# A change to a kernel

A Trainium2 kernel in raw Bass. Each change is traced through the code before it is run; then its result is given, and at the end why.

## The inputs

From the reference program:

~~~python
D_MODEL = 1024
BATCH = 1
SEQ = 256
DEPTH = 2
CHUNK = 64
EPS = 1e-6
GMLP_BLOCK = 128
A_HEADS = 4
A_WIDTH = D_MODEL // 2
A_HEAD_DIM = A_WIDTH // A_HEADS
POOL_WINDOWS = (2, 4, 8, 16)
B_GROUPS = len(POOL_WINDOWS)
B_WIDTH = D_MODEL // 2
B_GROUP_DIM = B_WIDTH // B_GROUPS
AB_IN_WIDTH = 2 * A_WIDTH + B_WIDTH
AB_OUT_WIDTH = A_WIDTH + B_WIDTH
RWKV_HEAD_DIM = 64
RWKV_HEADS = D_MODEL // RWKV_HEAD_DIM
DECAY_RANK = max(32, round(1.8 * D_MODEL ** 0.5 / 32) * 32)
AAA_RANK = max(32, round(1.8 * D_MODEL ** 0.5 / 32) * 32)
MV_RANK = max(32, round(1.3 * D_MODEL ** 0.5 / 32) * 32)
GATE_RANK = max(32, round(0.6 * D_MODEL ** 0.8 / 32) * 32)
GN_EPS = 64e-5
FFN_HIDDEN = ((8 * D_MODEL // 3 + 255) // 256) * 256
N_EVEN = (DEPTH + 1) // 2
N_ODD = DEPTH // 2
DEPTH_2 = 1
CONV_DIM = 1024
CONV_KERNEL = 31
N_HEADS = 8
QK_NOPE_DIM = 128
QK_ROPE_DIM = 64
V_HEAD_DIM = 128
Q_LORA_RANK = 384
KV_LORA_RANK = 256
ROPE_THETA = 10000.0
Q_BLOCK = 128
N_BRANCHES = 2
def setup_inputs(seed=0):
    out = dict(first_inputs(seed))
    for name, value in second_inputs(seed + 1).items():
        if name != "x":
            out[name + "_2"] = value
    return out
def setup_inputs(seed=0):
    import zlib
    import numpy as np
    out = dict(_drawn_inputs(seed))
    spreads = {}
    factors = {'ffn_norm': 2.889,
     'final_norm': 2.98,
     'sgu_gain': 6.13,
     'rwkv_w1': 8.0,
     'rwkv_w2': 8.0,
     'rwkv_a0': 3.2,
     'rwkv_a1': 3.386,
     'rwkv_a2': 3.439,
     'rwkv_k_k': 3.658,
     'rwkv_ln_w': 3.125,
     'rwkv_ln_b': 6.662,
     'b_ada_2': 3.875,
     'g_pre_mix_2': 7.677,
     'g_post_mix_2': 28.172,
     'g_pre_mlp_2': 24.687,
     'g_post_mlp_2': 30.048,
     'conv_b_2': 64.0,
     'conv_norm_g_2': 44.976,
     'conv_norm_b_2': 200.0,
     'q_norm_g_2': 8.0,
     'kv_norm_g_2': 8.0}
    for name, (base, spread) in spreads.items():
        noise = np.random.default_rng([zlib.crc32(name.encode()), seed]).standard_normal(out[name].shape)
        drawn = base * np.exp(spread * noise) if base else spread * noise
        out[name] = __import__('jax').numpy.asarray(drawn.astype(out[name].dtype))
    for name, factor in factors.items():
        out[name] = (out[name] * factor).astype(out[name].dtype)
    return out
~~~

## The kernel

This version passes the check below. Parts that the changes do not touch are left out, as marked.

~~~python
from contextlib import ExitStack
import numpy as np
import concourse.bass as bass
from concourse import mybir
F32 = mybir.dt.float32
F32R = mybir.dt.float32r
I32 = mybir.dt.int32
ACT = mybir.ActivationFunctionType
ALU = mybir.AluOpType
AX_X = mybir.AxisListType.X
P = 128
D = 1024
# ... lines 13 to 33 left out
SLOT = 2048
# ... lines 35 to 50 left out
    MI[_n] = MCH
    MCH += _w
MFREQ = MCH + 2
NMASK = MFREQ + 32
def constants():
    a = np.arange(P)
    r, c = a[:, None], a[None, :]
    same = (r // CH) == (c // CH)
    j, i = r % CH, np.arange(CH)[None, :]
    near = (j // 16) == (i // 16)
    m = {
        "ident": r == c,
        "unit": j == i,
        "diag_ts": (i < j) & near,
        "off_ts": (i < j) & ~near,
        "diag_st": (j < i) & near,
        "strict_st": j < i,
        "upto_st": j <= i,
        "near": near,
        "incl_st": (r <= c) & same,
    }
    out = np.zeros((P, NMASK), np.float32)
    assert MI["causal"] == MI["zero"] + P
    for n, v in m.items():
        out[:, MI[n]:MI[n] + v.shape[1]] = v
    out[:, MI["causal"]:MI["causal"] + P] = np.where(c <= r, 0.0, -1e30)
    out[:, MCH:MCH + 2] = (r // CH) == np.arange(2)[None, :]
    freq = 1.0 / (np.float32(10000.0) ** (np.arange(0, ROPE, 2, dtype=np.float32) / np.float32(ROPE)))
    out[:, MFREQ:MFREQ + 32] = freq.astype(np.float32)[None, :]
    out[:, MEPS] = EPS
    pool = np.zeros((P, 3, 4, P), np.float32)
    for g, w in enumerate(WINDOWS):
        inside = (r <= c) & (r > c - w)
        pool[:, 0, g] = np.where(inside, 1.0 / np.minimum(c + 1, w), 0.0) - (r == c)
        pool[:, 1, g] = np.where(inside, 1.0 / w, 0.0) - (r == c)
        pool[:, 2, g] = np.where(r - P > c - w, 1.0 / w, 0.0)
    return out, pool.reshape(P, 12 * P).astype(np.float32)
SHARED = {
    "ff_act": (("ffn0.act", 22), ("ffn1.act", 22), ("mlp.act", 16)),
    "ff_mT": (("ffn0.mT", 12), ("ffn1.mT", 12), ("mlp.mT", 16)),
    "ff_h": (("ffn0.h", 12), ("ffn1.h", 12), ("mlp.h", 16)),
    "ff_gh": (("ffn0.gh", 12), ("ffn1.gh", 12), ("mlp.gh", 16)),
    "ff_gl": (("ffn0.gl", 12), ("ffn1.gl", 12), ("mlp.gl", 16)),
    "dma_1": (("conv_rows", 16), ("wkv.a0", 128), ("fin_vec", 16)),
    "dma_2": (("more_masks", 16), ("wkv.a1", 128), ("post_vec", 32)),
    "dma_3": (("x_loaded", 16), ("near_stored", 32)),
    "dma_4": (("sgu_w", 16), ("near_loaded", 32)),
# ... lines 98 to 104 stand in the diff
    "pe_3": (("mix0.T", 4), ("ffn1.T", 4)),
    "pe_4": (("spatial", 2),),
    "pe_5": (("pooled_T", 2), ("pre.T", 4)),
    "pe_6": (("yb_T", 2),),
    "pe_7": (("ya_T", 2), ("u_T", 4)),
    "pe_8": (("ffn0.T", 4), ("lq.T", 3)),
    "pe_9": (("mix1.T", 4), ("ro_T", 3)),
    "pe_10": (("rank_T", 4), ("at.s", 8)),
    "pe_11": (("logit", 8), ("at.T", 8)),
    "pe_12": (("cum", 1), ("conv_mm", 8)),
    "pe_18": (("ffn0.out", 4), ("ffn1.out", 4), ("ukv.k", 1), ("out.t", 4), ("mlp.out", 3)),
    "pe_13": (("rk_T", 2), ("pc_T", 1), ("at.o", 8)),
    "pe_14": (("wkv.T", 8), ("cmean", 1)),
    "pe_15": (("wkv.gram_b", 4), ("cvar", 1)),
    "pe_16": (("wkv.gram_ts", 4), ("ym.T", 4)),
    "pe_17": (("wkv.gram_k", 4), ("pre2.T", 4)),
    "act_1": (("mix0.sq", 1), ("gn_sq", 4), ("pre2.std", 2)),
    "act_2": (("mix0.std", 1), ("gn_std", 4), ("pre2.xh", 4)),
    "act_3": (("mix0.xh", 8), ("wkv.r2a", 4), ("rw.xh", 4), ("post2.sq", 4)),
    "act_4": (("u_ready", 2), ("ffn1.sq", 1), ("post2.std", 2)),
    "act_5": (("v_ready", 2), ("wkv.r4a", 4), ("ffn1.std", 1)),
    "act_6": (("v_std", 1), ("ffn1.xh", 8)),
    "act_7": (("zb_ready", 2), ("wkv.done", 4), ("fin.sq", 2)),
    "act_8": (("ab.yh", 4), ("fin.std", 2)),
    "act_9": (("ab.xh", 2), ("pre.sq", 2), ("fin.root", 1)),
    "act_10": (("in0.hi", 2), ("ffn0.sq", 1), ("pre.std", 2)),
    "act_11": (("ffn0.std", 1), ("pre.xh", 4), ("fin.h", 2)),
    "act_12": (("ffn0.xh", 8), ("k_xh", 1), ("pre.hA", 8), ("sincos", 1)),
    "act_13": (("c_act", 1), ("rw_mu", 1), ("glu.half", 1), ("glu_s", 8)),
    "act_14": (("mix1.sq", 2), ("rkg", 2), ("lat", 4)),
    "act_15": (("mix1.std", 2), ("u_put", 4)),
    "act_16": (("mix1.hA", 8), ("lat_std", 1)),
    "act_17": (("rk", 2), ("rank", 3), ("gatev", 8)),
    "act_18": (("sig", 4), ("lq.xh", 5)),
    "act_19": (("rate", 4), ("qn", 4)),
    "act_20": (("rkv.xh", 6), ("vt", 4)),
    "act_21": (("rkv", 12), ("at.pT", 8)),
    "act_22": (("kk_sq", 1), ("lat_n", 4), ("qraw", 2)),
    "act_23": (("kk_norm", 1), ("kn", 4)),
    "act_24": (("cum_read", 4), ("lat_ss", 4), ("ro_put", 3)),
    "act_25": (("exps", 4), ("at.p", 16)),
    "act_26": (("pc", 1), ("at.e", 16)),
    "act_27": (("wkv.ar", 4), ("at.xh", 8)),
    "act_28": (("wkv.bka", 2), ("conv_pe", 2)),
    "act_29": (("wkv.gkvc", 4), ("csq", 2)),
    "act_30": (("cv_std", 1),),
    "act_31": (("cv_act", 8), ("post2.a", 2)),
    "act_32": (("wkv.r1c", 4), ("cv.xh", 4), ("pre2.hA", 8)),
# ... lines 153 to 203 left out
def B(name):
    return BASE.get(name, 0)
IN_ORDER = (1, 2, 0)
OUT_ORDER = ((1, 1), (0, 1), (0, 0), (1, 0))
O_ORDER = ((0, 0), (1, 0), (0, 1), (1, 1))
class Plan:
    def __init__(self):
        self.uses, self.loads, self.next = [0, 0, 0], [0, 0, 0], 2
        self.order, self.at = [], {}
        self.spared = [0, 0, 0]
    def block(self, name, width=SLOT, dmas=1, slot=None, spare=False):
# ... lines 215 to 217 left out
        self.at[name] = (s, self.uses[s], self.loads[s], width)
# ... lines 219 to 222 left out
        self.at[name] = (list(self.uses), list(self.loads))
# ... lines 224 to 230 left out
def make_plan():
# ... lines 232 to 242 left out
    for (n, k), s, dmas in zip(O_ORDER, (2, 0, 1, 2), (1, 1, 8, 1)):
# ... lines 244 to 267 left out
def build(nc, A, masks_d, pool_d, out):
    plan = make_plan()
    ctx = ExitStack()
    with ctx:
# ... lines 272 to 274 left out
        def S(name):
            name = HOME.get(name, name)
            if name not in sems:
                sems[name] = ctx.enter_context(nc.semaphore(name.replace(".", "_")))
            return sems[name]
        raw = sb("raw", [P, 3, SLOT])
# ... lines 281 to 283 left out
        wh, wh_plain = rounded("wh", [P, 3, SLOT])
        wl, wl_plain = rounded("wl", [P, 3, SLOT])
# ... lines 286 to 292 left out
        spare = [[nc.alloc_sbuf_tensor_at(f"spare{n}{part}", [P, SLOT], F32R, offset=wide_at + 4 * 2048 * SPARE_AT[n][part])
# ... lines 294 to 302 left out
        ones = sb("ones", [P, P])
# ... lines 304 to 357 left out
        hi_ready = [S(f"hi_ready{i}") for i in range(3)]
        lo_ready = [S(f"lo_ready{i}") for i in range(3)]
        w_used = [S(f"w_used{i}") for i in range(3)]
        def f32(ap):
            return ap.bitcast(F32)
        def used(eng, name):
            s, use, _, _ = plan.at[name]
# ... lines 365 to 373 left out
        def sources(name):
            s, _, _, width = plan.at[name]
# ... lines 376 to 403 left out
        def ada_raw(l, k, n):
            i, third = (7, 3)[k % 2], (2, 9)[l]
            return W(i, n * D, D) if n < 2 else W(third, (k % 2) * D, D)
# ... lines 407 to 409 left out
        def _(sp):
            def load_block(name):
                s, use, _, _ = plan.at[name]
                if name == ("o",) + O_ORDER[0]:
                    recurrence_loads()
                if name[0] == "o" and name[1:] != O_ORDER[-1]:
# ... lines 416 to 422 left out
            def in_place(name):
                s, use, _, _ = plan.at[name]
                sp.wait_ge(w_used[s], use)
                sp.dma_start(wl_plain[:, s * SLOT:(s + 1) * SLOT].rearrange("p (a n) -> p a n", a=4), kblock(SRC["o"], name[1] * 512, 512, name[2]))\
                  .then_inc(raw_loaded[s], 16)
            def recurrence_loads():
                used(sp, ("v", 0, 1))
                sp.dma_start(G2(wl_plain)[:, 0:D], A["rwkv_g2"][0][0:P, :]).then_inc(S("g2"), 16)
                sp.dma_start(G2(wl_plain)[0:GRANK - P, D:2 * D], A["rwkv_g2"][0][P:GRANK, :]).then_inc(S("g2"), 16)
                sp.dma_start(LN(wh_plain)[:, 0:D], A["rwkv_ln_w"][0].partition_broadcast(P)).then_inc(S("ln_vec"), 16)
                sp.dma_start(LN(wh_plain)[:, D:2 * D], A["rwkv_ln_b"][0].partition_broadcast(P)).then_inc(S("ln_vec"), 16)
                in_place(("o",) + O_ORDER[0])
                in_place(("o",) + O_ORDER[1])
# ... lines 436 to 443 left out
                s, use, _, _ = plan.at["o", *O_ORDER[2]]
                sp.wait_ge(w_used[s], use)
                for a, step in enumerate(("gkv", "mt", "r1", "m2")):
                    r0, n0 = O_ORDER[2][1] * 512 + a * P, O_ORDER[2][0] * 512
                    for i in range(2):
                        sp.wait_ge(S("wkv." + step), B("wkv." + step) + 3 + i)
                        c0 = s * SLOT + a * 512 + i * 256
                        sp.dma_start(wl_plain[:, c0:c0 + 256], SRC["o"][r0:r0 + P, n0 + i * 256:n0 + (i + 1) * 256]).then_inc(raw_loaded[s], 16)
            def near_in(hh):
                if hh == 0:
                    sp.wait_ge(S("near_rows"), B("near_rows") + 4)
# ... lines 455 to 497 left out
            def load_ffn(l):
                uses, _ = plan.at[f"ffn{l}"]
# ... lines 500 to 543 left out
            def load_mlp():
                uses, _ = plan.at["mlp"]
# ... lines 546 to 599 left out
        def _(pool):
            nc.gpsimd.memset(ones[:, :], 1.0).then_inc(S("ones"), 1)
            pool.wait_ge(S("ones"), B("ones") + 1)
            nc.gpsimd.memset(lowr[64:65, 0:2 * SEQ], 1.0).then_inc(S("lowr_one"), 1)
            pool.wait_ge(S("lowr_one"), B("lowr_one") + 1)
            nc.gpsimd.memset(near_u[:, :], 0.0).then_inc(S("near_zero"), 1)
            pool.wait_ge(S("near_zero"), B("near_zero") + 1)
            nc.gpsimd.memset(near_u[:, :].rearrange("p (i c) -> p i c", c=17)[:, :, 0:1], 1.0).then_inc(S("near_unit"), 1)
            pool.wait_ge(S("near_unit"), B("near_unit") + 1)
            pool.wait_ge(S("wst"), B("wst") + 1)
            pool.wait_ge(S("lowr_one"), B("lowr_one") + 1)
# ... lines 611 to 624 left out
                        .then_inc(S(name + "_tree"), 16)
                pool.wait_ge(S(name + "_tree"), B(name + "_tree") + 160)
            pool.wait_ge(S("wst_masked"), B("wst_masked") + 1)
            pool.wait_ge(S("ada_step"), ADA_STEPS * KT)
            partition_sums(ada_md, wide[:, 0:3 * D], "ada", ADA_PARTS[0:3])
            for n, m_ in enumerate(ADA_PARTS[0:3]):
                columns_in(ada_md, n, m_, "(k p) -> p k")
            vv = W3(6, NT)
            pool.wait_ge(S("scaled"), B("scaled") + 16)
            pool.wait_ge(S("rkv"), B("rkv") + 12)
            def by_head(ap):
                return ap.rearrange("p (h c) -> p h c", c=HD)
            tmps = WKV_TMP(W, raw, xh_plain)
            def near_rows(g):
                blocks = tmps[g]["xt"].rearrange("p (y u b c) -> p y u b c", y=2, u=4, b=4)
                pairs = tmps[g]["xt"].rearrange("p (u n) -> p u n", u=8)
                rows = NEAR_ROWS(W, g // 2).rearrange("p (y g u c) -> p y g u c", y=2, g=2, u=4)[:, :, g % 2]
                pool.wait_ge(S("wkv.nc"), B("wkv.nc") + g + 1)
                nc.gpsimd.tensor_tensor(pairs[:, :, 0:32], pairs[:, :, 0:32], pairs[:, :, 32:64], ALU.add).then_inc(S("near_rows"), 1)
                pool.wait_ge(S("near_rows"), B("near_rows") + 2 * g + 1)
                nc.gpsimd.tensor_tensor(rows, blocks[:, :, :, 0, :], blocks[:, :, :, 1, :], ALU.add).then_inc(S("near_rows"), 1)
            for hh in range(2):
                o, n0 = slice(512 * hh, 512 * hh + 512), B("fold") + 4 * hh
                for t in range(NT):
                    b0 = t * RH + 8 * hh
                    nc.gpsimd.tensor_tensor(by_head(BTERM(W, side, gh_plain, gl_plain, hh, t)), by_head(vv[:, t, o]),
                                            bon[:, b0:b0 + 8].unsqueeze(2).to_broadcast([P, 8, HD]), ALU.mult).then_inc(S("fold"), 1)
                pool.wait_ge(S("ln_vec"), B("ln_vec") + 32)
                for t in range(NT):
                    bt = BTERM(W, side, gh_plain, gl_plain, hh, t)
                    pool.wait_ge(S("fold"), n0 + 1 + t)
                    nc.gpsimd.tensor_tensor(bt, bt, LN(wh_plain)[:, D + 512 * hh:D + 512 * hh + 512], ALU.add).then_inc(S("fold"), 1)
                if hh == 0:
                    near_rows(0)
                    near_rows(1)
            near_rows(2)
            near_rows(3)
            for hh in range(2):
                o, n0 = slice(512 * hh, 512 * hh + 512), B("fold") + 8 + 4 * hh
                pool.wait_ge(S("gate_out"), B("gate_out") + 2 * (hh + 1))
                if hh == 0:
                    pool.wait_ge(S("wkv.y1"), B("wkv.y1") + 2)
                for t in range(NT):
                    bt = BTERM(W, side, gh_plain, gl_plain, hh, t)
                    pool.wait_ge(S("fold"), n0)
                    nc.gpsimd.tensor_tensor(bt, bt, GATE(xl_plain, hh, t), ALU.mult).then_inc(S("fold"), 1)
                for t in range(NT):
# ... lines 672 to 677 stand in the diff
                pool.wait_ge(S("centred"), B("centred") + 3 + t)
                nc.gpsimd.tensor_tensor(gate, gate, W3(0, NT)[:, t, 512:D], ALU.mult).then_inc(S("fold"), 1)
            pool.wait_ge(S("ada_step"), 2 * ADA_STEPS * KT)
            partition_sums(gate_md, wide[:, 0:3 * D], "gate", ADA_PARTS[3:6])
            for n, m_ in enumerate(ADA_PARTS[3:6]):
                columns_in(gate_md, n, m_, "(p k) -> p k" if n else "(k p) -> p k", "mod_in_2")
            pool.wait_ge(S("gates"), B("gates") + 2)
            for n, m_ in ((1, 2), (2, 5)):
                pool.dma_start(gate_md[0, n * D:(n + 1) * D].rearrange("(p k) -> p k", p=P), modc[:, m_ * KT:(m_ + 1) * KT]).then_inc(S("gate_back"), 16)
            pool.wait_ge(S("gate_back"), B("gate_back") + 32)
            for n, dst in ((1, GB1(W)), (2, side[:, :])):
                pool.dma_start(dst, gate_md[0, n * D:(n + 1) * D].partition_broadcast(P)).then_inc(S("gate_in"), 16)
        @block.tensor
        def _(pe):
            def mm3(o, lh, ll, rh, rl, start, stop):
                pe.matmul(o, lh, rh, start=start, stop=False)
                pe.matmul(o, ll, rh, start=False, stop=False)
                return pe.matmul(o, lh, rl, start=False, stop=stop)
            def tok(t):
                return slice(t * P, (t + 1) * P)
            def spin(bank, n):
                for _ in range(n):
                    pe.matmul(ps[:, bank, 0:P], ident, ident, start=True, stop=True)
            def arrive(name):
                s, use, _, _ = plan.at[name]
                pe.wait_ge(lo_ready[s], use + 1)
                return s
            def half(s, kts, outs, n, start, stop, j0=0, home=None):
                hi, lo = home or (wh[:, s, :], wl[:, s, :])
                for t in range(NT):
                    for j, kt in enumerate(kts):
                        w = slice((j0 + j) * n, (j0 + j + 1) * n)
                        m = mm3(outs[t], xh[:, kt, tok(t)], xl[:, kt, tok(t)], hi[:, w], lo[:, w],
                                start and j == 0, stop and j == len(kts) - 1)
                return m
            def quarter(s, kts, t, o, start, stop, home=None):
                hi, lo = home or (wh[:, s, :], wl[:, s, :])
                for kt in kts:
                    j = kt % 4
                    w = slice(j * 512, (j + 1) * 512)
                    m = mm3(o, xh[:, kt, tok(t)], xl[:, kt, tok(t)], hi[:, w], lo[:, w], start and j == 0, stop and j == 3)
                return m
            def linear(what, xname, n_chunks, xcount=0, n=512, free=None, after=None, by_tile=False, c0=0):
                for c in range(c0, n_chunks):
                    if free:
                        free(c)
                    o = [ps[:, 2 * t + c if by_tile else 2 * (c % 2) + t, 0:n] for t in range(NT)]
# ... lines 725 to 763 left out
            def down_part(s, j, first):
                for t in range(NT):
                    for n in range(2):
                        w = slice(j * D + n * 512, j * D + (n + 1) * 512)
                        m = mm3(ps[:, 2 * t + n, :], gh[:, j, tok(t)], gl[:, j, tok(t)], wh[:, s, w], wl[:, s, w], first and j == 0, False)
                return m
            def last_down(name):
                for t in range(NT):
                    for n in range(2):
                        for j in range(2):
                            w = slice(j * D + n * 512, j * D + (n + 1) * 512)
                            m = mm3(ps[:, 2 * t + n, :], xh[:, j, tok(t)], xl[:, j, tok(t)], wh[:, 0, w], wl[:, 0, w], False, j == 1)
# ... lines 776 to 779 left out
            def ffn_loop(l, added, turned_first):
                f = f"ffn{l}"
                uses, _ = plan.at[f]
# ... lines 783 to 787 left out
                def down_tile(j, t):
                    for n in range(2):
                        w = slice(j * D + n * 512, j * D + (n + 1) * 512)
                        m = mm3(ps[:, 2 * t + n, :], gh[:, j, tok(t)], gl[:, j, tok(t)], wh[:, 2, w], wl[:, 2, w], False, False)
                    return m
                def last_down_part(t, n, j):
                    w = slice(j * D + n * 512, j * D + (n + 1) * 512)
                    return mm3(ps[:, 2 * t + n, :], xh[:, j, tok(t)], xl[:, j, tok(t)], wh[:, 0, w], wl[:, 0, w], False, j == 1)
# ... lines 796 to 853 left out
            def mlp_loop():
                uses, _ = plan.at["mlp"]
                def up(s, use, t, kts=range(KT)):
# ... lines 857 to 859 left out
                    for kt in kts:
                        m = mm3(ps[:, 4 + s, t * FC:(t + 1) * FC], xh[:, kt, tok(t)], xl[:, kt, tok(t)],
                                wh[:, s, kt * FC:(kt + 1) * FC], wl[:, s, kt * FC:(kt + 1) * FC],
# ... lines 863 to 865 left out
                def up_turned(s, use, halves=range(2)):
                    pe.wait_ge(lo_ready[s], uses[s] + use + 1)
                    pe.wait_ge(lo_ready[s], uses[s] + 1)
                    for j in halves:
                        for kt in range(KT):
                            w = slice(kt * FC + j * P, kt * FC + (j + 1) * P)
                            m = mm3(ps[:, 4 + s, j * SEQ:(j + 1) * SEQ], wh[:, s, w], wl[:, s, w], xh[:, kt, :], xl[:, kt, :],
# ... lines 873 to 923 left out
            pe.wait_ge(S("ones"), B("ones") + 1)
            for _ in range(14):
                pe.matmul(ps[:, 1, 0:P], ones[:, :], ones[:, :], start=True, stop=True)
# ... lines 927 to 1067 left out
            def logits(n):
                def products():
                    pe.wait_ge(S("rw_w2"), B("rw_w2") + 64)
                    pe.wait_ge(S("rank"), B("rank") + 2)
                    pe.wait_ge(S("lowr_one"), B("lowr_one") + 1)
# ... lines 1073 to 1249 left out
            g2 = G2(wl_plain)
# ... lines 1251 to 1260 left out
            def next_state(hh, c):
                pe.wait_ge(S("wkv.st"), B("wkv.st") + 2 * hh + 2)
                if c == 2:
                    pe.wait_ge(S("state"), B("state") + 2 * hh + 1)
                f, src, b = WKV_F(W, c), WKV_S(W, side, c), NS_BANK[hh][c - 1]
                for j in range(4):
                    for e in range(2):
                        rows, o = slice(64 * e, 64 * e + 64), slice(256 * hh + j * HD, 256 * hh + (j + 1) * HD)
                        m = pe.matmul(ps[rows, b, j * HD:(j + 1) * HD], f[rows, o], src[rows, o], start=True, stop=True)
                m.then_inc(S("state_F"), 1)
# ... lines 1271 to 1278 left out
                            m = pe.matmul(ps[64 * p:64 * p + 64, Y_BANK[hh][t] + e, j * HD:(j + 1) * HD],
                                          E2(wide, t, 4 * hh + j)[rows, 64 * p:64 * p + 64], src[rows, o], start=True, stop=True)
                m.then_inc(S("y_T"), 1)
            for g in (0, 2):
                flip(g)
                flip(g + 1)
                for x in range(2):
                    gram(g, x)
                    gram(g + 1, x)
                gram_ts(g)
                gram_ts(g + 1)
                if g == 0:
                    gram_v(0)
                    gram_v(1)
                gate_product(g // 2, 0, 2)
                gate_product(g // 2, 1, 6)
            for g in (0, 2):
                if g == 2:
                    gram_v(2)
                    gram_v(3)
                    pe.wait_ge(S("wkv.gkvc"), B("wkv.gkvc") + 3)
                    next_state(0, 1)
                off_block(g)
                if g == 2:
                    pe.wait_ge(S("wkv.gkvc"), B("wkv.gkvc") + 4)
                    next_state(0, 2)
                    from_states(0, 0)
                off_block(g + 1)
                if g == 2:
                    from_states(0, 1)
                for step in (applied, off_square, off_1, off_2, out_parts, state_parts, turn_q):
                    step(g)
                    step(g + 1)
            y = W3(0, NT)
            def y_transposes(hh, t):
                pe.wait_ge(S("y_gated"), B("y_gated") + 2 * hh + t + 1)
                for kt in range(4 * hh, 4 * hh + 4):
                    m = turn(ps[:, RW_BANKS[kt // 2], (kt % 2) * SEQ + t * P:(kt % 2) * SEQ + (t + 1) * P], y[:, t, kt * P:(kt + 1) * P])
                    if t == NT - 1 and kt % 2:
                        m.then_inc(S("rw.T"), 1)
            def o_part(c, k, t, js=range(4)):
                s = arrive(("o", c, k))
                for j in js:
                    kt, w = 4 * k + j, slice(j * 512, (j + 1) * 512)
                    m = mm3(ps[:, 2 * c + t, :], xh[:, kt, tok(t)], xl[:, kt, tok(t)], wh[:, s, w], wl[:, s, w],
                            kt == 0, kt == KT - 1)
                if t == NT - 1 and js[-1] == 3:
# ... lines 1326 to 1333 stand in the diff
            pe.wait_ge(S("rw.xl"), B("rw.xl") + 2)
            o_part(0, 0, 0, (0, 1))
            from_states(1, 1)
            pe.wait_ge(S("rw.xl"), B("rw.xl") + 4)
            o_part(0, 0, 0, (2, 3))
            o_part(0, 0, 1)
            o_part(1, 0, 0)
            pe.wait_ge(S("ysum"), B("ysum") + 4)
            y_transposes(1, 0)
            o_part(1, 0, 1, (0, 1))
# ... lines 1344 to 1349 stand in the diff
            o_part(0, 1, 1)
            o_part(1, 1, 0)
            pe.wait_ge(S("mix1.add"), B("mix1.add") + 2)
            raw_transposes("ffn1", (0, 1))
            o_part(1, 1, 1)
            ffn_loop(1, "mix1.add", "pre")
            def first_glu():
                o = [ps[:, t, :] for t in range(NT)]
                s0, s1 = arrive(("glu", 0, 0)), plan.at["glu", 0, 1][0]
                spin(7, 8)
                pe.wait_ge(S("pre.xl"), B("pre.xl") + 2)
                quarter(s0, range(0, 4), 0, o[0], True, False, spare[0])
                arrive(("glu", 0, 1))
                pe.wait_ge(S("pre.xl"), B("pre.xl") + 4)
                quarter(s1, range(4, 5), 0, o[0], False, True)
                tile_transposes("pre", 1)
                quarter(s1, range(5, 8), 0, o[0], False, True)
                pe.wait_ge(S("pre.xl"), B("pre.xl") + 6)
                quarter(s0, range(0, 4), 1, o[1], True, False, spare[0]).then_inc(w_used[s0], 1)
                pe.wait_ge(S("pre.xl"), B("pre.xl") + 8)
                quarter(s1, range(4, 8), 1, o[1], False, True).then_inc(w_used[s1], 1)
            first_glu()
            def glu_free(c):
                if c >= 2:
                    pe.wait_ge(S("glu"), B("glu") + 2 * (c - 1))
            def turn_u(c):
                def turns():
                    pe.wait_ge(S("glu"), B("glu") + 2 * (c + 1))
                    for j in range(2):
                        for t in range(NT):
                            m = turn(ps[:, 4 + c, j * SEQ + t * P:j * SEQ + (t + 1) * P],
                                     W(U_AT[c][0], U_AT[c][1] + t * 256 + j * P, P))
                    m.then_inc(S("u_T"), 1)
                return turns
            linear("glu", "pre.xl", 4, c0=1, free=glu_free, after={(1, 0): turn_u(0), (2, 0): turn_u(1), (3, 0): turn_u(2)})
            for n, nw in ((0, QL), (1, KL + ROPE)):
                pe.wait_ge(S("glu"), B("glu") + 2 * (n + 3))
                o = [ps[:, 2 * (n % 2) + t, 0:nw] for t in range(NT)]
                for k in range(2):
                    s = arrive(("lat", n, k))
                    half(s, range(4 * k, 4 * k + 4), o, nw, k == 0, k == 1).then_inc(w_used[s], 1)
                    if (n, k) == (0, 0):
                        turn_u(3)()
            lat = W(3, 0, 2 * 704).rearrange("p (t n) -> p t n", t=NT)
            def turn_latents():
                pe.wait_ge(S("lat_n"), B("lat_n") + 4)
                pe.wait_ge(S("u_put"), B("u_put") + 4)
# ... lines 1397 to 1412 left out
            for j in range(4):
                s = arrive(("uq", j))
                w4 = [x[:, s, 0:3 * 384].rearrange("p (k i c) -> p k i c", k=3, i=2) for x in (wh, wl)]
# ... lines 1416 to 1439 left out
            for j in range(2):
                s = arrive(("ukv", j))
                w4 = [x[:, s, :].rearrange("p (k i c) -> p k i c", k=2, i=4) for x in (wh, wl)]
# ... lines 1443 to 1522 left out
            def conv_mean():
                pe.wait_ge(S("at.xl"), B("at.xl") + NH)
                pe.wait_ge(S("cv_sum"), B("cv_sum") + 1)
                pe.matmul(ps[:, 4, 0:SEQ], ones[:, :], sq[:, 0, :], start=True, stop=True).then_inc(S("cmean"), 1)
            def conv_var():
                pe.wait_ge(S("cv_sum"), B("cv_sum") + 2)
                pe.matmul(ps[:, 5, 0:SEQ], ones[:, :], sq[:, 0, :], start=True, stop=True).then_inc(S("cvar"), 1)
# ... lines 1530 to 1564 left out
            def out_part(c, k, t):
                s = arrive(("out", c, k))
                hi, lo = spare[c] if k else (wh[:, s, :], wl[:, s, :])
# ... lines 1568 to 1585 left out
        def _(act):
# ... lines 1587 to 1591 left out
            def split_hi(s, use, loaded, width=SLOT, spared=0):
# ... lines 1593 to 1597 left out
                act.activation(wh[:, s, 0:width], raw[:, s, 0:width], ACT.Copy).then_inc(hi_ready[s], 1)
# ... lines 1599 to 1638 left out
            def spare_hi(n):
                s, _, loaded, _ = plan.at["out", n, 1]
                act.wait_ge(raw_loaded[s], loaded)
                act.activation(spare[n][0][:, :], raw[:, s, :], ACT.Copy).then_inc(hi_ready[s], 1)
            def split_in_place(name):
                s, use, loaded, _ = plan.at[name]
                act.wait_ge(raw_loaded[s], loaded)
                act.wait_ge(w_used[s], use)
                act.activation(wh[:, s, :], wl_plain[:, s * SLOT:(s + 1) * SLOT], ACT.Copy).then_inc(hi_ready[s], 1)
# ... lines 1648 to 1753 left out
            act.wait_ge(S("ones"), B("ones") + 1)
            act.activation(first, ones[:, 0:1], ACT.Identity)
            act.wait_ge(S("cols"), B("cols") + 1)
            s0, _, loaded, _ = plan.at["ab_in", 1, 0]
            norm_hi("mix0", "mix_norm", 0, kps=(0,))
            act.wait_ge(S("in0.raw"), B("in0.raw") + 16)
            for kt in range(2):
                o = slice(kt * 512, (kt + 1) * 512)
                act.activation(wh[:, s0, o], raw[:, s0, o], ACT.Copy).then_inc(S("in0.hi"), 1)
            norm_hi("mix0", "mix_norm", 0, kps=(1,))
            act.wait_ge(raw_loaded[s0], loaded)
            act.activation(wh[:, s0, D:2 * D], raw[:, s0, D:2 * D], ACT.Copy).then_inc(hi_ready[s0], 1)
            norm_hi("mix0", "mix_norm", 0, kps=(2, 3))
            s1, _, loaded, _ = plan.at["ab_in", 1, 1]
            act.wait_ge(raw_loaded[s1], loaded)
            act.activation(wh[:, s1, 0:D], raw[:, s1, 0:D], ACT.Copy).then_inc(S("in1.hi"), 1)
            act.activation(wh[:, s1, D:2 * D], raw[:, s1, D:2 * D], ACT.Copy).then_inc(hi_ready[s1], 1)
# ... lines 1771 to 1823 left out
            def first_k_block():
                s, _, loaded, _ = plan.at["k", 0, 0]
                act.wait_ge(raw_loaded[s], loaded)
                act.wait_ge(S("ada_step"), ADA_STEPS * KT)
                act.activation(spare[2][0][:, :], raw[:, s, :], ACT.Copy).then_inc(hi_ready[s], 1)
# ... lines 1829 to 1991 left out
            split_in_place(("o",) + O_ORDER[0])
# ... lines 1993 to 1999 left out
            split_in_place(("o",) + O_ORDER[1])
            act.wait_ge(S("near_rows"), B("near_rows") + 8)
# ... lines 2002 to 2004 left out
            for g in (0, 2):
# ... lines 2006 to 2023 left out
                if g == 2:
                    act.wait_ge(S("fold"), B("fold") + 16)
                    split_in_place(("o",) + O_ORDER[2])
# ... lines 2027 to 2035 left out
            split(("o",) + O_ORDER[3])
# ... lines 2037 to 2048 left out
            def first_glu_block():
                s, _, loaded, _ = plan.at["glu", 0, 0]
                act.wait_ge(raw_loaded[s], loaded)
                act.wait_ge(S("gate_stored"), B("gate_stored") + 16)
                act.activation(spare[0][0][:, :], raw[:, s, :], ACT.Copy).then_inc(hi_ready[s], 1)
            def second_glu_block():
                s, use, loaded, _ = plan.at["glu", 0, 1]
                act.wait_ge(raw_loaded[s], loaded)
                act.wait_ge(w_used[s], use)
                act.activation(wh[:, s, 0:1024], raw[:, s, 0:1024], ACT.Copy).then_inc(S("glu.half"), 1)
                act.activation(wh[:, s, 1024:SLOT], raw[:, s, 1024:SLOT], ACT.Copy).then_inc(hi_ready[s], 1)
# ... lines 2060 to 2312 left out
        def _(v):
# ... lines 2314 to 2318 left out
            def split_lo(s, use, width=SLOT):
                v.wait_ge(hi_ready[s], use + 1)
                if not isinstance(use, int):
                    v.wait_ge(hi_ready[s], 1)
                v.tensor_tensor(wl[:, s, 0:width], raw[:, s, 0:width], f32(wh[:, s, 0:width]), ALU.subtract).then_inc(lo_ready[s], 1)
            def split_lo_half(s, use, part):
                o = slice(part * SLOT // 2, (part + 1) * SLOT // 2)
                v.wait_ge(hi_ready[s], use + 1)
                m = v.tensor_tensor(wl[:, s, o], raw[:, s, o], f32(wh[:, s, o]), ALU.subtract)
                if part:
                    m.then_inc(lo_ready[s], 1)
            def split(*names):
                for name in names:
                    s, use, _, width = plan.at[name]
                    split_lo(s, use, width)
            def spare_lo(n):
                s, use, _, _ = plan.at["out", n, 1]
                v.wait_ge(hi_ready[s], use + 1)
                v.tensor_tensor(spare[n][1][:, :], raw[:, s, :], f32(spare[n][0][:, :]), ALU.subtract).then_inc(lo_ready[s], 1)
# ... lines 2338 to 2354 left out
            def norm_lo(name, gain, base, kps=range(4)):
                for kp in kps:
                    v.wait_ge(S(name + ".xh"), B(name + ".xh") + 2 * kp + 2)
                    for j in range(2):
                        kt = 2 * kp + j
                        v.scalar_tensor_tensor(out=xl[:, kt, :], in0=ps[:, 4 + kp, j * SEQ:(j + 1) * SEQ], scalar=col(gain, base + kt),
                                               in1=f32(xh[:, kt, :]), op0=ALU.mult, op1=ALU.subtract).then_inc(S(name + ".xl"), 1)
# ... lines 2362 to 2378 left out
            def modulated_lo(name, t, k):
                o, tk = slice(4 * k, 4 * k + 4), slice(t * P, (t + 1) * P)
                v.tensor_tensor(xl[:, o, tk], hT_of[name][:, o, tk], f32(xh[:, o, tk]), ALU.subtract).then_inc(S(name + ".xl"), 2)
            def copy_lo(name, banks, kps=range(4)):
                for kp, b in enumerate(banks):
# ... lines 2384 to 2387 left out
                    v.tensor_tensor(xl[:, o, :], ps[:, b, :].rearrange("p (a n) -> p a n", a=2), f32(xh[:, o, :]), ALU.subtract)\
# ... lines 2389 to 2420 left out
            def ffn_loop(f, uses, between=None):
# ... lines 2422 to 2433 left out
                def turned_units(i):
                    v.wait_ge(S(f + ".gh"), B(f + ".gh") + i + 1)
                    v.tensor_tensor(gl[:, 0:2, :], ps[:, 6, :].rearrange("p (a n) -> p a n", a=2), f32(gh[:, 0:2, :]), ALU.subtract)\
# ... lines 2437 to 2452 left out
            def last_turned(f, t):
                o = slice(t * P, (t + 1) * P)
                v.wait_ge(S(f + ".gh"), B(f + ".gh") + NFFN + t)
                v.tensor_tensor(xl[:, 0:2, o], ps[:, 6, :].rearrange("p (a n) -> p a n", a=2)[:, :, o], f32(xh[:, 0:2, o]), ALU.subtract)\
                 .then_inc(S(f + ".gl"), 1)
            def mlp_loop():
                uses, _ = plan.at["mlp"]
                free = [n - m for n, m in zip(uses, plan.spared)]
                def rows_body(c):
# ... lines 2462 to 2471 left out
                    v.tensor_tensor(gl[:, 0:2, :], ps[:, 6, :].rearrange("p (a n) -> p a n", a=2), f32(gh[:, 0:2, :]), ALU.subtract)\
# ... lines 2473 to 2475 left out
                def body(c, s, use):
# ... lines 2477 to 2489 left out
                    v.tensor_tensor(lo[:, 0:2, :], hmid[:, :, :], f32(hi[:, 0:2, :]), ALU.subtract).then_inc(S("mlp.gl"), 1)
# ... lines 2491 to 2504 left out
            for kt in range(2):
                o = slice(kt * 512, (kt + 1) * 512)
                v.wait_ge(S("in0.hi"), B("in0.hi") + kt + 1)
                v.tensor_tensor(wl[:, s0, o], raw[:, s0, o], f32(wh[:, s0, o]), ALU.subtract).then_inc(S("in0.lo"), 1)
            norm_lo("mix0", "mix_norm", 0, kps=(1,))
            v.wait_ge(hi_ready[s0], 1)
            v.tensor_tensor(wl[:, s0, D:2 * D], raw[:, s0, D:2 * D], f32(wh[:, s0, D:2 * D]), ALU.subtract).then_inc(lo_ready[s0], 1)
            norm_lo("mix0", "mix_norm", 0, kps=(2, 3))
            s1, use1, _, _ = plan.at["ab_in", 1, 1]
            v.wait_ge(S("in1.hi"), B("in1.hi") + 1)
            v.tensor_tensor(wl[:, s1, 0:D], raw[:, s1, 0:D], f32(wh[:, s1, 0:D]), ALU.subtract).then_inc(S("in1.lo"), 1)
            v.wait_ge(hi_ready[s1], use1 + 1)
            v.tensor_tensor(wl[:, s1, D:2 * D], raw[:, s1, D:2 * D], f32(wh[:, s1, D:2 * D]), ALU.subtract).then_inc(lo_ready[s1], 1)
# ... lines 2518 to 2541 left out
            for b in range(2):
                v.wait_ge(S("ab.yh"), B("ab.yh") + 2 * (b + 1))
                for j in range(2):
                    kt = 2 * b + j
                    v.scalar_tensor_tensor(out=xl[:, kt, :], in0=ps[:, 6 + b, j * SEQ:(j + 1) * SEQ], scalar=col("pool_scale", kt),
                                           in1=f32(xh[:, kt, :]), op0=ALU.mult, op1=ALU.subtract).then_inc(S("ab.xl"), 1)
# ... lines 2548 to 2556 left out
            for b in range(2):
                v.wait_ge(S("ab.xh"), B("ab.xh") + b + 1)
                o = slice(4 + 2 * b, 6 + 2 * b)
                v.tensor_tensor(xl[:, o, :], ps[:, 4 + b, :].rearrange("p (a n) -> p a n", a=2), f32(xh[:, o, :]), ALU.subtract)\
# ... lines 2561 to 2571 left out
            def first_k_rest():
                s, use, _, _ = plan.at["k", 0, 0]
                v.wait_ge(hi_ready[s], use + 1)
                v.tensor_tensor(spare[2][1][:, :], raw[:, s, :], f32(spare[2][0][:, :]), ALU.subtract).then_inc(lo_ready[s], 1)
# ... lines 2576 to 2584 left out
            def difference(t):
# ... lines 2586 to 2590 left out
                v.tensor_tensor(xx[:, :, a:b], hT[:, :, a - 1:b - 1], hT[:, :, a:b], ALU.subtract).then_inc(S("mix1.xx"), 1)
# ... lines 2592 to 2612 left out
            def mix_lo(n, src, k):
                v.wait_ge(S("rkv.xh"), B("rkv.xh") + 2 * n + k + 1)
                o = slice(4 * k, 4 * k + 4)
                v.tensor_tensor(xl[:, o, :], src[:, o, :], f32(xh[:, o, :]), ALU.subtract).then_inc(S("rkv.xl"), 4)
# ... lines 2617 to 2626 left out
            v.tensor_tensor(xl[:, 0:2, :], W3(3, KT)[:, 0:2, :], f32(xh[:, 0:2, :]), ALU.subtract).then_inc(S("rkv.xl"), 2)
# ... lines 2628 to 2630 left out
            v.tensor_tensor(xl[:, 2:4, :], W3(3, KT)[:, 2:4, :], f32(xh[:, 2:4, :]), ALU.subtract).then_inc(S("rkv.xl"), 2)
# ... lines 2632 to 2695 left out
            for t in range(NT):
                for c in range(2):
# ... lines 2698 to 2701 left out
                    v.tensor_tensor(W(buf, 1024, 512), ps[:, 4 + n, :], sig[:, t, o], ALU.subtract).then_inc(S("cum_prev"), 1)
# ... lines 2703 to 2768 left out
            def left_product(s):
                _, _, u22, m12 = corners(s)
                link(small_products(s, m12, u22, near_part(s)))
            def right_product(s, last=False):
                u11, u12, _, _ = corners(s)
# ... lines 2774 to 2778 left out
            def near(hh):
# ... lines 2780 to 2782 left out
                else:
                    v.wait_ge(S("near_unit"), B("near_unit") + 1)
                _, u12, _, m12 = corners(1)
# ... lines 2786 to 2797 left out
            def inverse_out(g):
# ... lines 2799 to 2801 left out
                else:
                    v.wait_ge(S("near_rows"), B("near_rows") + 2 * g + 6)
# ... lines 2804 to 2843 left out
            def split_in_place(name, part):
                s, use, _, _ = plan.at[name]
                o, at = slice(part * 1024, (part + 1) * 1024), s * SLOT + part * 1024
                v.wait_ge(hi_ready[s], use + 1)
                m = v.tensor_tensor(wl[:, s, o], wl_plain[:, at:at + 1024], f32(wh[:, s, o]), ALU.subtract)
                if part:
                    m.then_inc(lo_ready[s], 1)
# ... lines 2851 to 2881 left out
            def gated(hh, t):
# ... lines 2883 to 2886 left out
                if hh == 0:
                    link(v.tensor_tensor(of_heads(hh, t), of_heads(hh, t), per_head_of(gvar, hh, t), ALU.mult))
                    v.wait_ge(S("fold"), B("fold") + 12)
                    link(v.tensor_tensor(y[:, t, o], y[:, t, o], GATE(xl_plain, hh, t), ALU.mult))
                else:
                    v.wait_ge(S("fold"), B("fold") + 17 + t)
# ... lines 2893 to 2896 left out
            first, second, third = [("o",) + n for n in O_ORDER[:3]]
# ... lines 2898 to 2903 left out
                for step in (mask_k, mask_x):
                    step(g)
                    step(g + 1)
                if g == 0:
                    near(0)
                    left_product(8)
                    near_last()
            inverse_out(0)
            inverse_out(1)
            for g in (0, 2):
                if g == 0:
                    near(1)
                else:
                    carry(0, 1)
                    split_in_place(second, 0)
                    carry(0, 2)
                    read_in(0, 0)
                    split_in_place(second, 1)
                    read_in(0, 1)
                y1_out(g)
                if g == 2:
                    centre(0, 0)
                y1_out(g + 1)
                if g == 0:
                    left_product(8)
                for step in (ym2_out, r2_out):
                    step(g)
                    step(g + 1)
                r4_out(g)
                if g == 2:
                    centre(0, 1)
                    variance(0, 0)
                    variance(0, 1)
                r4_out(g + 1)
                if g == 0:
                    near_last()
                else:
                    gated(0, 0)
                q_out(g)
                if g == 0:
                    split_in_place(first, 0)
                else:
                    gated(0, 1)
                q_out(g + 1)
                v.wait_ge(S("wkv.near"), B("wkv.near") + 2)
                state_out(g)
                state_out(g + 1)
                if g == 0:
# ... lines 2952 to 2958 stand in the diff
            read_in(1, 0)
            centre(1, 0)
            read_in(1, 1)
            centre(1, 1)
            variance(1, 0)
            variance(1, 1)
            gated(1, 0)
            gated(1, 1)
            split_in_place(third, 1)
            copy_lo("rw", RW_BANKS, (2, 3))
            split(("o", 1, 1))
            add_linear("o", "mix1.add", 0)
            split_lo(0, plan.at["ffn1"][0][0])
            norm_lo("ffn1", "ffn_norm", KT, kps=(0, 1))
            add_linear("o", "mix1.add", 1)
            split_lo(1, plan.at["ffn1"][0][1])
            norm_lo("ffn1", "ffn_norm", KT, kps=(2, 3))
            v.wait_ge(S("mix1.add"), B("mix1.add") + 4)
            row_scales("ffn1")
            v.wait_ge(S("ffn1.rs"), B("ffn1.rs") + 1)
            upad = U_PAD(wide)
            u_ = plan.at["ffn1"][0]
            modulation(0, 0, sc1, "g_pre_mix_2")
            s_glu, use_glu, _, _ = plan.at["glu", 0, 1]
            def first_glu_rest():
                s, use, _, _ = plan.at["glu", 0, 0]
                v.wait_ge(hi_ready[s], use + 1)
                v.tensor_tensor(spare[0][1][:, :], raw[:, s, :], f32(spare[0][0][:, :]), ALU.subtract).then_inc(lo_ready[s], 1)
            def second_glu_rest(part):
                o = slice(1024 * part, 1024 * part + 1024)
                if part == 0:
                    v.wait_ge(S("glu.half"), B("glu.half") + 1)
                else:
                    v.wait_ge(hi_ready[s_glu], use_glu + 1)
                m = v.tensor_tensor(wl[:, s_glu, o], raw[:, s_glu, o], f32(wh[:, s_glu, o]), ALU.subtract)
                if part:
                    m.then_inc(lo_ready[s_glu], 1)
            def fin_u(t, c):
                o = slice(c * 512, (c + 1) * 512)
                v.wait_ge(S("ffn1.add"), B("ffn1.add") + 2 * t + c + 1)
                v.tensor_tensor(u_fin[:, t, o], h[:, t, o], W(8, c * 512, 512), ALU.mult).then_inc(S("fin.u"), 1)
            ffn_loop("ffn1", u_, first_glu_rest)
            v.wait_ge(S("fin_vec"), B("fin_vec") + 16)
            add_down("ffn1", u_, 0, 0)
            fin_u(0, 0)
            add_down("ffn1", u_, 0, 1)
            fin_u(0, 1)
            last_turned("ffn1", 1)
# ... lines 3007 to 3036 left out
            def conv(n):
                for _ in range(min(n, len(taps))):
# ... lines 3039 to 3055 left out
            def angles():
# ... lines 3057 to 3065 left out
                link(v.tensor_scalar(turns, turns, 12582912.0, None, ALU.subtract))
# ... lines 3067 to 3105 left out
            for b in range(3):
                v.wait_ge(S("lq.xh"), B("lq.xh") + min(2 * b + 2, 5))
                for kt in range(2 * b, min(2 * b + 2, 5)):
                    v.scalar_tensor_tensor(out=latent(1, kt), in0=ps[:, 4 + b, (kt % 2) * SEQ:(kt % 2 + 1) * SEQ],
                                           scalar=col("q_norm_g_2", kt) if kt < 3 else col("kv_norm_g_2", kt - 3), in1=f32(latent(0, kt)),
                                           op0=ALU.mult, op1=ALU.subtract).then_inc(S("lq.xl"), 1)
# ... lines 3112 to 3128 left out
            v.tensor_tensor(dst[:, :, :, 0, :], dst[:, :, :, 0, :], src[:, :, :, 1, :], ALU.subtract)
# ... lines 3130 to 3139 left out
            def out_lo(i):
                v.wait_ge(S("at.xh"), B("at.xh") + i + 1)
                v.tensor_tensor(xl[:, i, :], ps[:, 4 + i % 2, 0:SEQ], f32(xh[:, i, :]), ALU.subtract).then_inc(S("at.xl"), 1)
# ... lines 3143 to 3200 left out
            for k in range(2):
                o = slice(4 * k, 4 * k + 4)
                v.tensor_tensor(cv[:, o, :], cv[:, o, :], cmean.unsqueeze(1).to_broadcast([P, 4, SEQ]), ALU.subtract).then_inc(S("cv_c"), 1)
# ... lines 3204 to 3223 left out
            for j in range(4):
                v.wait_ge(S("cv.xh"), B("cv.xh") + j + 1)
                o = slice(2 * j, 2 * j + 2)
                v.tensor_tensor(xl[:, o, :], cv[:, o, :], f32(xh[:, o, :]), ALU.subtract).then_inc(S("cv.xl"), 2)
# ... lines 3228 to 3304 left out
def G2(wl_plain):
    return wl_plain[:, SLOT:2 * SLOT]
def LN(wh_plain):
    return wh_plain[:, SLOT:2 * SLOT]
# ... lines 3309 to 3384 left out
def kernel(**inputs):
# ... lines 3386 to 3393 left out
    a = np.concatenate([np.reshape(inputs[name], (-1, P)) for name, _ in VECTORS])
# ... lines 3395 to 3407 left out
~~~

## The check

Each version is built for the chip and then run in the instruction-level simulator with its race detector on. The run must end, and the outputs must be finite and agree with the reference within bounds. A version can fail by a data race, a semaphore race, a deadlock, NaN or inf, wrong values, a read of memory that it has not written, or a refusal by the build. The simulator fills memory that was never written with NaN and refuses most reads of bytes that still belong to an earlier tile.

## Change 1, to the kernel above

~~~diff
--- before.py
+++ after.py
@@ -98,7 +98,7 @@
     "dma_5": (("x_first", 16), ("sgu_gain", 16), ("inverse_stored", 32)),
     "dma_6": (("ada_stored", 16), ("ada_tree", 160), ("mod_in", 48), ("gate_stored", 16), ("gate_tree", 160), ("mod_in_2", 48),
               ("gate_back", 32), ("gate_in", 32)),
-    "pool_1": (("ones", 1), ("fold", 18)),
+    "pool_1": (("ones", 1), ("fold", 18), ("third_lo", 1)),
     "pool_2": (("lowr_one", 1), ("near_zero", 1), ("near_unit", 1), ("near_rows", 8)),
     "pe_1": (("cols_T", 1), ("y_T", 4)),
     "pe_2": (("conv_T", 1), ("wst_T", 1), ("rw.T", 4)),
@@ -672,6 +672,10 @@
                     gate = GATE(xl_plain, hh, t)
                     pool.wait_ge(S("fold"), n0 + 1 + t)
                     nc.gpsimd.tensor_tensor(gate, gate, LN(wh_plain)[:, o], ALU.mult).then_inc(S("fold"), 1)
+            s, use, _, _ = plan.at["o", *O_ORDER[2]]
+            pool.wait_ge(hi_ready[s], use + 1)
+            nc.gpsimd.tensor_tensor(wl[:, s, 0:1024], wl_plain[:, s * SLOT:s * SLOT + 1024], f32(wh[:, s, 0:1024]), ALU.subtract)\
+                .then_inc(S("third_lo"), 1)
             for t in range(NT):
                 gate = GATE(xl_plain, 1, t)
                 pool.wait_ge(S("fold"), B("fold") + 16)
@@ -1326,8 +1330,8 @@
                     m.then_inc(w_used[s], 1)
             pe.wait_ge(S("wkv.st"), B("wkv.st") + 3)
             y_transposes(0, 0)
+            next_state(1, 1)
             y_transposes(0, 1)
-            next_state(1, 1)
             pe.wait_ge(S("wkv.done"), B("wkv.done") + NG)
             from_states(1, 0)
             next_state(1, 2)
@@ -1344,6 +1348,7 @@
             y_transposes(1, 1)
             o_part(1, 0, 1, (2, 3))
             pe.wait_ge(S("rw.xl"), B("rw.xl") + 6)
+            pe.wait_ge(S("third_lo"), B("third_lo") + 1)
             o_part(0, 1, 0, (0, 1))
             pe.wait_ge(S("rw.xl"), B("rw.xl") + 8)
             o_part(0, 1, 0, (2, 3))
@@ -2952,7 +2957,6 @@
                     inverse_out(2)
                     inverse_out(3)
                     split_in_place(first, 1)
-            split_in_place(third, 0)
             carry(1, 1)
             copy_lo("rw", RW_BANKS, (0, 1))
             carry(1, 2)
~~~

### Trace

1. The hunks in order.
 - `pool_1` gains `("third_lo", 1)` after `("ones", 1), ("fold", 18)`.
 - GpSimd gets a wait on `hi_ready[s]` and a subtract into `wl[:, s, 0:1024]`, incrementing `third_lo`. It stands between the second `hh` loop and the last `t` loop.
 - PE runs `next_state(1, 1)` before `y_transposes(0, 1)`.
 - PE waits `third_lo` before `o_part(0, 1, 0, (0, 1))`.
 - VectorE loses `split_in_place(third, 0)`.

2. Shared semaphore. `S` maps a name to its home through `HOME`, and `B` adds a base. The lines that fill `BASE` are left out. The use of `B(name)` with (name, count) lists means that a base is the sum of the counts before it: ones 0, fold 1, third_lo 19. This requires that all 18 fold increments precede that of `third_lo`. Do they?

3. Count `fold` on GpSimd. The first `hh` loop gives two products and two adds per trip, hence 8. The second gives two `bt` products and two `gate` products per trip, hence 16. The physical value is then 1 + 16 = 17. The new subtract stands here and makes it 18. The last loop's two gate products follow and make 19 and 20. So `third_lo` is incremented between fold 16 and fold 17, contrary to the list order.

4. Which waits shift?
 - GpSimd's `pool.wait_ge(S("fold"), B("fold") + 16)` asks for 17, unaffected.
 - ScalarE's `B("fold") + 16` before `split_in_place(("o",) + O_ORDER[2])` asks for 17, also unaffected. `LN(wh_plain)` lies in slot 1 and the third block has slot 1 in `(2, 0, 1, 2)`, so its readers are still finished before `wh` is written.
 - VectorE's `v.wait_ge(S("fold"), B("fold") + 17 + t)` asks for 18 at t=0 and 19 at t=1. Value 18 now comes from the subtract, and 19 from the gate product of t=0. Each wait passes one product early.

5. What does the early wait leave unordered? The last loop does `nc.gpsimd.tensor_tensor(gate, gate, W3(0, NT)[:, t, 512:D], ALU.mult)`, writing `GATE(xl_plain, 1, t)` and reading the second half of `y`. The body of `gated` after the hh=1 wait is left out. Its hh=0 branch takes `GATE(xl_plain, hh, t)` and writes `y[:, t, o]`, and for hh=1 this wait is the printed handoff of the folded product. Either consuming the gate or overwriting `y` conflicts with the product.

6. Might another wait supply the order? GpSimd's product waits `centred` + 3 + t, so VectorE's centring comes before it; that is the opposite direction. VectorE then runs `variance(1, 0)`, `variance(1, 1)` and `gated(1, 0)`, with no printed return wait besides `fold`. The product may happen to finish during the variances, but that is timing. The Trainium skill's architecture page says that engines run in parallel and synchronise only through semaphores. The handoff for t=0, and likewise for t=1, is unordered.

7. Is it a semaphore race instead? GpSimd's queue is strict FIFO according to the Trainium skill's PSUM page, and all the increments in question come from it. In queue order, 18 belongs to the subtract and 19 and 20 to the products. The wrong increment meets each wait consistently, so the direct consequence is a memory race. A detector that judges Q7 completion otherwise leaves some room for a semaphore report.

8. PE's new wait asks for 19 + 1 = 20, met by the last gate product, later than the subtract. It is therefore stronger than needed. Can it hang? The last product needs `centred` + 4, from `centre(1, 1)`, whose PE input `from_states(1, 1)` is issued earlier. GpSimd's wait on `hi_ready` is fed by ScalarE after fold 16, which is already issued. No cycle appears.

9. The subtract itself has all operands in SBUF. The in-place read of `wl_plain` and write of `wl` match element for element; `hi_ready` comes after ScalarE's loaded wait. VectorE keeps columns 1024 to 2047 and increments `lo_ready` with part 1, so `arrive` still counts. Columns 0 to 1023 are covered by the wait for 20 before their first matmul.

10. The PE move: `next_state(1, 1)` waits `wkv.st` + 4. VectorE issues `gated(0, 1)` before the group 2 and 3 `state_out` calls, and no printed need runs through `y_transposes(0, 1)`. `NS_BANK` is left out, so bank reuse is not settled here; no fault is shown.

11. Weighing: the increment placed out of list order is certain on every schedule. It releases `gated(1, 0)` after the subtract rather than after the gate product. The forecast is a data race on the hh=1 gate or `y` half between GpSimd and VectorE. A semaphore report is second, wrong values third.

Verdict before the run: it fails with a data race (chance of passing: 5 in 100).

### Result

The version failed with a data race.

~~~text
RaceCondition: Single-core race (core 0)
READ(xl_plain_52) without proper synchronization with prior op WRITE(xl_plain_52) which is Pool instruction #50, but this READ is only synchronized with Pool instructions through #49.
Prior Instruction I-697 :  PL TensorTensor wait:S[dve_39]>=3 out=[dt.float32@xl_plain_52_set+1024:[[2048, 128], [1, 512]]] in=[dt.float32@xl_plain_52_set+1024:[[2048, 128], [1, 512]], dt.float32@wide_set+512:[[22528, 128], [1, 512]]] op=AluOpType.mult  update:S[pool_1]++1
Current Instruction I-7590 : DVE TensorTensor wait:S[pool_1]>=18 out=[dt.float32@wide_set+512:[[22528, 128], [1, 512]]] in=[dt.float32@xl_plain_52_set+1024:[[2048, 128], [1, 512]], dt.float32@small_set+176:[[512, 128], [1, 8], [0, 64]]] op=AluOpType.mult  update:S[dve_chain]++1
~~~

## Trying a fix

Steps 3 to 5 found it. VectorE's `pool_1` wait for 18 is met by the subtract, Pool #49; the `xl_plain` gate product, #50, makes 19. `third_lo` belongs after the finished `near_rows` in `pool_2`, base 11; this restores both `fold` handoffs and keeps the subtract's place.

~~~diff
--- before.py
+++ after.py
@@ -99,6 +99,6 @@
     "dma_6": (("ada_stored", 16), ("ada_tree", 160), ("mod_in", 48), ("gate_stored", 16), ("gate_tree", 160), ("mod_in_2", 48),
               ("gate_back", 32), ("gate_in", 32)),
-    "pool_1": (("ones", 1), ("fold", 18), ("third_lo", 1)),
-    "pool_2": (("lowr_one", 1), ("near_zero", 1), ("near_unit", 1), ("near_rows", 8)),
+    "pool_1": (("ones", 1), ("fold", 18)),
+    "pool_2": (("lowr_one", 1), ("near_zero", 1), ("near_unit", 1), ("near_rows", 8), ("third_lo", 1)),
     "pe_1": (("cols_T", 1), ("y_T", 4)),
     "pe_2": (("conv_T", 1), ("wst_T", 1), ("rw.T", 4)),
~~~

`fold` counts 17 and 18 again name the gate products. `pool_2` reaches 11 before the subtract makes 12, and ScalarE's wait for `near_rows` + 8 precedes the `hi_ready` that releases it, so the added increment is ordered after all counted ones. PE now waits for exactly the subtract. The remaining risk is the earlier `next_state(1, 1)`, whose bank in `NS_BANK` is left out, and any left-out use of `pool_2`. Chance of passing: 85 in 100.

The patched version passed the check.

The pass bears out the reading of the race and shows no hang or second fault; the patched version was not run on a chip. The patch cures the fault: values 18 and 19 of `pool_1` are again the two gate products. It gives up no part of the change and no overlap, and PE's wait for 12 on `pool_2` is met by the subtract itself. The concern over the bank in `NS_BANK` rested on left-out lines; no run tested the `next_state(1, 1)` move alone.

## Why change 1 failed

Bases on a shared semaphore are summed in list order, so a wait finds its own event only if the issuing engine raises the counts in that order. The rule comes from `SHARED` and `B`. Before the change, nothing on `pool_1` stood between fold 16 and the two gate products, which kept the counts true.

A chip would be exposed too: the architecture page of the Trainium skill says that engines synchronise only through semaphores and calls unsynced access a real hazard. Not run on one.

The trace in hindsight. The forecast was right, and for the true cause. Steps 3 and 4 decided it by their count of `pool_1`. The message names the gate read, and its output at `wide` +512 settles step 5's doubt over which operand conflicts: both do. It reports the handoff for t=0 only; that for t=1 rests on the same count.

Step 2 inferred the bases from left-out lines; the printed wait confirms fold's base of 1. Step 6's "no printed return wait" relied partly on left-out parts of `gated`, and the message bears it out. Step 7 left room for a semaphore report; a data race was what the check reported. Steps 8 to 10 found no hang, illegal operand or fault in the PE move; the patched version leaves those lines alone and passes. The new base turns step 8's wait for 20 on `pool_1` into one for 12 on `pool_2`, so that pass does not test whether the wait for 20 could hang.

To carry over. When a new increment is given a shared semaphore with bases summed in list order, check that its place in the list matches its place in the issuing engine's program, and recount every later wait on that semaphore.
